# A change to a kernel

A Trainium2 kernel in raw Bass. Each change is traced through the code before it is run; then its result is given, and at the end why.

## The inputs

From the reference program:

~~~python
D_MODEL = 2048
BATCH = 1
SEQ = 512
DEPTH = 1
GRID_W = 64
CTX_LEN = 256
MLA_HEADS = 8
MLA_NOPE = 128
MLA_ROPE = 64
MLA_QK_DIM = MLA_NOPE + MLA_ROPE
MLA_V = 128
MLA_Q_RANK = 512
MLA_KV_RANK = 256
NA_HEADS = 8
NA_HEAD_DIM = 128
NA_KH = 8
NA_KW = 16
MLA_OUT = MLA_HEADS * MLA_V
NA_WIDTH = NA_HEADS * NA_HEAD_DIM
MIX_WIDTH = MLA_OUT + NA_WIDTH
IN_MLA = MLA_Q_RANK + MLA_KV_RANK + MLA_ROPE
IN_WIDTH = IN_MLA + 3 * NA_WIDTH
N_EXPERTS = 16
EC_CAPACITY_FACTOR = 2
D_EXPERT = 1024
ROPE_THETA = 10000.0
EPS = 1e-6
Q_BLOCK = 128
N_MOD = 6
MLA_SCALE = MLA_QK_DIM ** -0.5
NA_SCALE = NA_HEAD_DIM ** -0.5
kernel_name = "hybrid_mla_natten_ec_moe_dit"
_drawn_inputs = setup_inputs
def setup_inputs(seed: int = 0) -> dict:
    key = jax.random.key(seed)
    ks = jax.random.split(key, 32)
    f32 = jnp.float32
    D = D_MODEL
    def nrm(k, shape, scale):
        return jax.random.normal(k, shape, f32) * scale
    def gain(k, shape):
        return 1.0 + 0.02 * jax.random.normal(k, shape, f32)
    return {
        "x": nrm(ks[0], (BATCH, SEQ, D), 1.0),
        "c": nrm(ks[1], (BATCH, D), 1.0),
        "ctx": nrm(ks[2], (BATCH, CTX_LEN, D), 1.0),
        "c_ctx": nrm(ks[3], (D,), 1.0),
        "w_mod": nrm(ks[4], (DEPTH, D, N_MOD * D), 0.5 * D ** -0.5),
        "b_mod": nrm(ks[5], (DEPTH, N_MOD * D), 0.01),
        "g_norm1": gain(ks[6], (DEPTH, D)),
        "w_in": nrm(ks[7], (DEPTH, D, IN_WIDTH), D ** -0.5),
        "g_qa": gain(ks[8], (DEPTH, MLA_Q_RANK)),
        "w_qb": nrm(ks[9], (DEPTH, MLA_Q_RANK, MLA_HEADS * MLA_QK_DIM), MLA_Q_RANK ** -0.5),
        "g_kva": gain(ks[10], (DEPTH, MLA_KV_RANK)),
        "w_kvb": nrm(ks[11], (DEPTH, MLA_KV_RANK, MLA_HEADS * (MLA_NOPE + MLA_V)), MLA_KV_RANK ** -0.5),
        "g_q_mla": gain(ks[12], (DEPTH, MLA_QK_DIM)),
        "g_k_mla": gain(ks[13], (DEPTH, MLA_QK_DIM)),
        "g_q_na": gain(ks[14], (DEPTH, NA_HEAD_DIM)),
        "g_k_na": gain(ks[15], (DEPTH, NA_HEAD_DIM)),
        "rpb_na": nrm(ks[16], (DEPTH, NA_HEADS, 2 * NA_KH - 1, 2 * NA_KW - 1), 0.1),
        "g_out_mla": gain(ks[17], (DEPTH, MLA_OUT)),
        "g_out_na": gain(ks[18], (DEPTH, NA_WIDTH)),
        "w_out": nrm(ks[19], (DEPTH, MIX_WIDTH, D), MIX_WIDTH ** -0.5),
        "g_norm2": gain(ks[20], (DEPTH, D)),
        "w_router": nrm(ks[21], (DEPTH, D, N_EXPERTS), D ** -0.5),
        "w_gate": nrm(ks[22], (DEPTH, N_EXPERTS, D, D_EXPERT), D ** -0.5),
        "w_up": nrm(ks[23], (DEPTH, N_EXPERTS, D, D_EXPERT), D ** -0.5),
        "w_down": nrm(ks[24], (DEPTH, N_EXPERTS, D_EXPERT, D), D_EXPERT ** -0.5),
    }
def setup_inputs(seed=0):
    import zlib
    import numpy as np
    out = dict(_drawn_inputs(seed))
    spreads = {}
    factors = {'b_mod': 3.359,
     'g_norm1': 8.0,
     'g_qa': 8.0,
     'g_kva': 8.0,
     'g_q_mla': 8.0,
     'g_k_mla': 8.0,
     'g_q_na': 8.0,
     'g_k_na': 8.0,
     'rpb_na': 8.0,
     'g_out_mla': 8.0,
     'g_out_na': 8.0,
     'g_norm2': 8.0}
    for name, (base, spread) in spreads.items():
        noise = np.random.default_rng([zlib.crc32(name.encode()), seed]).standard_normal(out[name].shape)
        drawn = base * np.exp(spread * noise) if base else spread * noise
        out[name] = __import__('jax').numpy.asarray(drawn.astype(out[name].dtype))
    for name, factor in factors.items():
        out[name] = (out[name] * factor).astype(out[name].dtype)
    return out
~~~

## The kernel

This version passes the check below. Parts that the changes do not touch are left out, as marked.

~~~python
from contextlib import ExitStack
import numpy as np
import concourse.bass as bass
from concourse import mybir
F32 = mybir.dt.float32
F32R = mybir.dt.float32r
U32 = mybir.dt.uint32
ALU = mybir.AluOpType
ACT = mybir.ActivationFunctionType
AX = mybir.AxisListType
P = 128
D = 2048
KD = D // P
SEQ = 512
CTX = 256
TOK = SEQ + CTX
LT = SEQ // P
AT = TOK // P
GRID_W = 64
ROWS = SEQ // GRID_W
# ... lines 21 to 32 left out
N_EXP = 16
F_EXP = 1024
CAP = 2 * SEQ // N_EXP
# ... lines 36 to 38 left out
NB = 512
MODB = D // NB
NEG = -3.0e38
KF = F_EXP // P
PAIRS = N_EXP // 2
# ... lines 44 to 59 left out
MOD_K = KD // (2 * MODB)
# ... lines 61 to 68 left out
W_KV = 4
W_NA = 8
# ... lines 71 to 206 left out
def out_plan():
# ... lines 208 to 217 left out
    nb = MODB - 1
    return plan + [("x1_turn", nb, LT - 1), ("route", nb, LT - 1), ("soft", 0, LT - 1)]
OUT_PLAN = out_plan()
class Arena:
    def __init__(self, tensor):
        self.tensor = tensor
    def take(self, at, *dims):
        at = int(at)
        n = int(np.prod(dims))
        flat = self.tensor[:, at:at + n]
        if len(dims) == 1:
            return flat
        names = "abc"[:len(dims)]
        sizes = dict(zip(names[1:], dims[1:]))
        return flat.rearrange(f"p ({' '.join(names)}) -> p {' '.join(names)}", **sizes)
def build_layer(nc, t, out):
    ctx = ExitStack()
    with ctx:
# ... lines 236 to 248 left out
        K = 256
        arena = Arena(sb("arena", [P, ARENA_KB * K]))
# ... lines 251 to 321 left out
        junk_d = arena.take(144 * K, NB)
        lgT = arena.take(146 * K, 2, P)
        x1 = arena.take(160 * K, LT, D)
# ... lines 325 to 330 left out
        act_on = [arena.take(16 * SLOT_AT[ACC_SLOTS[0]] * K, F_EXP)] + [arena.take(156 * K, F_EXP)] * (PAIRS - 1)
        xsT = arena.take(144 * K, KD, P)
        y_sb = [arena.take((152 + 2 * i) * K, NB) for i in range(2)]
        y_lo = [own(f"y_lo{i}", (152 + 2 * i) * K, NB) for i in range(2)]
        y_hi = [own(f"y_hi{i}", (156 + 2 * i) * K, NB) for i in range(2)]
        member_1 = arena.take(152 * K, LT, P)
        rows_0 = arena.take(148 * K, HALF)
# ... lines 338 to 343 stand in the diff
            flat = cst[:, at:at + n]
            return flat if len(dims) < 2 else flat.rearrange("p (a b) -> p a b", b=dims[1])
# ... lines 346 to 348 left out
        ident, sel = const("ident"), const("sel")
# ... lines 350 to 354 left out
        ones = sb("ones", [P, P])
        ccol = sb("ccol", [P, 2, KD])
# ... lines 357 to 362 stand in the diff
        mul2 = sb("mul2", [P, KD])
        shift2 = modcol2[:, 0:KD]
        halves = sb("halves", [P, 8])
        brow = sb("brow", [P, NB])
        member = brow[:].rearrange("p (t s) -> p t s", s=P)
        modrow = sb("modrow", [P, NB])
        w_router = const("cos2", KD, N_EXP)
        w_route = const("sin2", KD, N_EXP)
        st = sb("st", [P, 128])
        rope_t = sb("rope_t", [P, 2, ROPE])
        kpe_eps = sb("kpe_eps", [P, AT])
        lbrow = sb("lbrow", [1, N_EXP])
        lbias = sb("lbias", [P, N_EXP])
        logits = sb("logits", [P, LT, N_EXP])
# ... lines 377 to 383 stand in the diff
        rows_rs = [st[:, a:a + 1] for a in (29, 25)]
        x_ms, x_rstd = st[:, 0:AT], st[:, 6:6 + AT]
        qa_ss, qa_ms, qa_rstd = (st[:, a:a + 2] for a in (12, 14, 16))
        b_ss, b_ms, b_rstd = st[:, 18:22], st[:, 22:24], st[:, 24:26]
        n_ss, n_ms, n_rs = (st[:, a:a + 8] for a in (26, 34, 42))
        q_ss, q_ms, q_rs = (st[:, a:a + 8] for a in (50, 58, 66))
        k_ss, k_ms, k_rs = (st[:, a:a + 2] for a in (74, 76, 78))
# ... lines 391 to 394 left out
        e_sum, e_ms, e_rs, e_inv = (st[:, a:a + 4] for a in (0, 4, 8, 20))
        r_mx, r_nmx, r_sum, r_inv = (st[:, a:a + 2] for a in (12, 14, 16, 18))
        SM = ps("SM", [P, 1024])
        SN = ps("SN", [P, 512])
        TM = ps("TM", [P, 1024])
        TN = ps("TN", [P, 512])
        MJ = ps("MJ", [P, 512])
        TR = ps("TR", [P, 512])
# ... lines 403 to 407 left out
        SM2 = [SM[:, c * NB:c * NB + KEYS_2] for c in range(2)]
        SM_KEYS = SM[:].rearrange("p (a b) -> p a b", b=NB)[:, :, 0:KEYS_2]
# ... lines 410 to 415 stand in the diff
        c_step = sem("c_step")
        load_in = [sem(f"load_in{i}") for i in range(4)]
# ... lines 418 to 448 left out
        res_in, router_in = sem("res_in"), sem("router_in")
        y_full, y_free, x1_add = sem("y_full"), sem("y_free"), sem("x1_add")
        route_set, few_full, few_set = sem("route_set"), sem("few_full"), sem("few_set")
        xt_full, xt_free, lg_part, lg_take, lg_full = (sem(n) for n in ("xt_full", "xt_free", "lg_part", "lg_take", "lg_full"))
        e_sqd, e_sumd, e_msd, e_rsd = (sem(n) for n in ("e_sqd", "e_sumd", "e_msd", "e_rsd"))
# ... lines 454 to 459 stand in the diff
        moe_used, blocks_done = sem("moe_used"), sem("blocks_done")
        gate2_full, gate2_set, sum_gated, pay_set = sem("gate2_full"), sem("gate2_set"), sem("sum_gated"), sem("pay_set")
        xt2_full, xt2_free = sem("xt2_full"), sem("xt2_free")
        silu_done, act_done, at2_full, at2_free, y_done = (
            sem(n) for n in ("silu_done", "act_done", "at2_full", "at2_free", "y_done"))
        idx_full, idx_set, x1_out, rows_0_in, rows_1_in, rows_set = (
            sem(n) for n in ("idx_full", "idx_set", "x1_out", "rows_0_in", "rows_1_in", "rows_set"))
        y_high, y_low, mt_full, mt_set, add_full, acc_done = (
            sem(n) for n in ("y_high", "y_low", "mt_full", "mt_set", "add_full", "acc_done"))
# ... lines 469 to 498 left out
        def moe_count(n):
            slots = [moe_slot(m) for m in range(n + 1) if moe_lead(m) == m]
            own_slot = moe_slot(moe_lead(n))
# ... lines 502 to 507 stand in the diff
            def load_w(w):
                if w >= 3:
                    wait_used(sp, w - 3)
                if w < W_KV:
                    src = t["w_qa"][w]
                elif w < W_NA:
                    src = t["w_kv"][w - W_KV]
                else:
                    src = t["w_na"][(w - W_NA) // 4, (w - W_NA) % 4]
                n = src.shape[1]
                sp.dma_start(w_raw[w % 3][:, 0:n], src).then_inc(wr_in[w % 3], 16)
# ... lines 519 to 599 left out
            sp.dma_start(w_router, t["w_router"].rearrange("p (k e) -> p k e", e=N_EXP)).then_inc(router_in, 16)
            sp.dma_start(tri, t["tri"]).then_inc(router_in, 16)
# ... lines 602 to 607 stand in the diff
            moe_load(PRE - 1)
            for p in range(2, 2 * MODB):
                sp.wait_ge(y_full, LT * (p - 1))
                load_w_out(p)
                if p >= 3 and p % 2:
                    nb = p // 2 - 1
                    cols = slice(nb * NB, (nb + 1) * NB)
                    sp.wait_ge(x1_add, LT * (2 * nb + 2))
                    sp.wait_ge(wo_in[p % 2], 16 * (p // 2 + 1))
                    for tile in range(LT):
                        sp.dma_start(x1_block(nb, tile), x1[:, tile, cols]).then_inc(x1_out, 16)
# ... lines 619 to 643 left out
        def _(pe):
# ... lines 645 to 715 left out
            def turn(n):
# ... lines 717 to 719 left out
                if n < LT:
                    src = [norm_q[n % 2][:, i * P:(i + 1) * P] for i in range(4)]
                elif n < Q_ACC:
                    src = [norm_kv[n % 2][:, i * P:(i + 1) * P] for i in range(2)]
                else:
                    src = [na_nrm[n % 2][:, i, :] for i in range(4)]
# ... lines 726 to 852 left out
            def turn_probs(h, u):
# ... lines 854 to 859 left out
                src, dst, chunks = (probs_m, TM, AT) if u % 2 == 0 else (probs_n, TN, 4)
# ... lines 861 to 944 left out
            def keep_clock(n):
                for i in range(n):
                    pe.matmul(TM[:, NB:NB + P], ident[:], ones[:], start=True, stop=True)
# ... lines 948 to 954 left out
            def spread_shift():
                pe.wait_ge(few_set, 1)
                pe.matmul(MJ[:, 160:160 + N_EXP], ones[0:1, :], lbrow[:], start=True, stop=True).then_inc(few_full, 1)
            def turn_aff(tile):
                pe.wait_ge(lg_aff, tile + 1)
                pe.wait_ge(y_free, LT * 2 * MODB - 4)
                if tile >= 2:
                    pe.wait_ge(at_free, tile - 1)
                pe.transpose(AFF[tile % 2][0:N_EXP, 0:P], probs_r[:, tile, 0:N_EXP], ident[:]).then_inc(at_full, 1)
            for kind, a, tile in OUT_PLAN:
# ... lines 965 to 977 left out
                elif kind == "x1_turn":
                    if (a, tile) == (MODB - 1, LT - 1):
                        pe.wait_ge(y_free, LT * 2 * MODB - 1)
                        keep_clock(7)
                    turn_x1(a, tile)
                elif kind == "route":
                    if (a, tile) == (MODB - 1, LT - 1):
                        keep_clock(2)
# ... lines 986 to 1014 stand in the diff
                    if k == KD // 2:
                        pe.wait_ge(rows_set, 1)
                    at = (k - KD // 2) * P
                    pe.transpose((TR, MJ)[k % 2][:, 0:P], rows_0[:, at:at + P], ident[:]).then_inc(xt2_full, 1)
                    return
                for tile in range(LT):
                    mm = pe.matmul((TR, MJ)[k % 2][:, 0:P], x1[:, tile, k * P:(k + 1) * P], member[:, tile, :],
                                   start=(tile == 0), stop=(tile == LT - 1))
# ... lines 1023 to 1028 stand in the diff
                    pe.wait_ge(mt_set, pair)
                pe.wait_ge(xt2_free, 16 * pair + max(4 * (q - 1), 0))
# ... lines 1031 to 1045 left out
            def find_rows(pair):
                if pair:
                    pe.wait_ge(member_set, 2)
                pe.wait_ge(idx_set, pair + 1)
                for tile in range(LT):
                    mm = pe.matmul(SN[:, 0:2], (member, member_1)[pair][:, tile, :], token_no[:, tile, :], start=(tile == 0), stop=(tile == LT - 1))
                mm.then_inc(idx_full, 1)
# ... lines 1053 to 1064 left out
            def spread(pair, b, lo, hi):
                if lo == 0:
                    if b == 0:
                        pe.wait_ge(mt_set, pair + 1)
                    pe.wait_ge(y_low, 4 * pair + b + 1)
                for tile in range(lo, hi):
                    m = 16 * pair + LT * b + tile
                    if m >= 2:
                        pe.wait_ge(acc_done, m - 1)
                    rows, dst = memberT[:, tile * P:(tile + 1) * P], (SN, TN)[m % 2][:]
                    pe.matmul(dst, rows, y_hi[b % 2], start=True, stop=False)
                    pe.matmul(dst, rows, y_lo[b % 2], start=False, stop=True).then_inc(add_full, 1)
            GU = [SM[:, 0:512], SM[:, 512:1024], TM[:, 0:512], TM[:, 512:1024]]
            def gate_up(pair, k):
# ... lines 1079 to 1081 left out
                for b in range(4):
                    if pair and k == 0:
                        pe.wait_ge(y_done, 4 * pair - 3 + b)
                    for e in range(2):
                        mm = pe.matmul(GU[b][64 * e:64 * e + CAP, :], xsT[:, k, 64 * e:64 * e + CAP],
                                       w[:, 2 * (b // 2) + e, (b % 2) * NB:(b % 2 + 1) * NB],
                                       start=(k == 0), stop=(k == KD - 1))
# ... lines 1089 to 1094 stand in the diff
                if j >= 2:
                    pe.wait_ge(gate2_set, j - 1)
                row = slice(P // MOD_GROUP * j, P // MOD_GROUP * j + 1)
                pe.matmul((SN, TN)[j % 2][:], ones[row, :], modrow[row, :], start=True, stop=True).then_inc(gate2_full, 1)
            def turn_act(pair, more):
# ... lines 1100 to 1103 left out
                for q in range(2):
                    pe.wait_ge(act_done, 2 * pair + q + 1)
                    if pair:
                        pe.wait_ge(at2_free, 2 * pair)
                        pe.wait_ge(acc_done, 16 * pair)
# ... lines 1109 to 1126 left out
            for pair in range(PAIRS):
                more = pair + 1 < PAIRS
                for k in range(KD):
                    if pair == 0 and k == 0:
                        gather_first(0)
                        gather_first(1)
                    pe.wait_ge(xt2_free, KD * pair + k + 1)
# ... lines 1134 to 1141 stand in the diff
                        spread_gate2(k // 2 - 2)
                    if k == (12 if pair else 14):
# ... lines 1144 to 1146 left out
                if more:
# ... lines 1148 to 1151 left out
                for i in range(KF):
                    down(pair, i)
                    if more and i == (1 if pair else 0):
                        gather(pair + 1, 2)
                    if more and i == (3 if pair else 0):
                        gather(pair + 1, 3)
                    if more and i == 4:
# ... lines 1159 to 1165 stand in the diff
            sc.dma_start(cst[:, 0:CONSTS], t["consts"]).then_inc(const_in, 16)
            sc.wait_ge(c_in, 16)
            sc.activation(cexp[:], ccol[:], ACT.Exp, scale=-1.0).then_inc(c_step, 1)
# ... lines 1169 to 1174 left out
            def high(w, part=0):
# ... lines 1176 to 1180 left out
                sc.activation(w_hi[w % 2][:, cols], w_raw[w % 3][:, cols], ACT.Copy).then_inc(w_high, 1)
# ... lines 1182 to 1185 left out
            sc.copy(rstd_b[:, SEQ:TOK], TR[:, 0:CTX]).then_inc(rb_copied, 1)
# ... lines 1187 to 1194 left out
            def squares(n):
# ... lines 1196 to 1202 left out
                elif n < Q_ACC:
                    c = 2 * (n % 2)
                    sc.activation(junk_b[:, 0:KV_RANK], bank(n)[:, 0:KV_RANK], ACT.Square, accum_out=b_ss[:, c:c + 1])
                    sc.activation(junk_b[:, KV_RANK:KV_N], bank(n)[:, KV_RANK:KV_N], ACT.Square,
                                  accum_out=b_ss[:, c + 1:c + 2]).then_inc(ss_done, 1)
                else:
                    for i in range(4):
                        last = sc.activation(junk_b[:, i * P:(i + 1) * P], bank(n)[:, i * P:(i + 1) * P], ACT.Square,
                                             accum_out=n_ss[:, 4 * (n % 2) + i:4 * (n % 2) + i + 1])
# ... lines 1212 to 1253 left out
            def square_prep(g, i):
# ... lines 1255 to 1268 left out
                else:
                    sc.activation(junk_m[:, 0:NOPE], m_kv[g % 2][:, i - LT, 0:NOPE], ACT.Square,
                                  accum_out=k_ss[:, i % 2:i % 2 + 1]).then_inc(mj_squared, 1)
# ... lines 1272 to 1295 left out
            def softmax_exp(h, u):
# ... lines 1297 to 1300 left out
                if u % 2 == 0:
                    c = 4 * (h % 2) + tile
                    sc.wait_ge(m_rsd, PREP * h + tile + 1)
                    sc.activation(probs_m.rearrange("p (a b) -> p a b", b=KEYS_2), SM_KEYS, ACT.Exp, bias=nmx[:, 0:1], scale=q_rs[:, c:c + 1],
                                  accum_out=lsum[:, n % 4:n % 4 + 1]).then_inc(exp_done, 1)
# ... lines 1306 to 1318 left out
            def take_out(h, u):
                n, tile, group = UNITS * h + u, u // 2, u % 2
                one = rinv[:, n % 4:n % 4 + 1]
# ... lines 1322 to 1329 left out
                sc.activation(junk_c, o_sb[:, n % 2, :], ACT.Square,
                              accum_out=o_ss[:, LT * group + tile, h:h + 1]).then_inc(o_free, 1)
# ... lines 1332 to 1358 left out
            def router_exp(tile):
                one = slice(tile % 2, tile % 2 + 1)
                sc.wait_ge(lg_step, 3 * tile + 3)
                sc.activation(probs_r[:, tile, 0:N_EXP], logits[:, tile, :], ACT.Exp, bias=r_nmx[:, one],
                              accum_out=r_sum[:, one]).then_inc(lg_exp, 1)
            def take_x1(nb, tile):
# ... lines 1365 to 1375 left out
                sc.activation(junk_d, x1[:, tile, nb * NB:(nb + 1) * NB], ACT.Square,
                              accum_out=e_ss[:, tile, nb:nb + 1]).then_inc(e_sqd, 1)
            for kind, a, tile in OUT_PLAN:
# ... lines 1379 to 1383 left out
                if (kind, a) == ("route", MODB - 1):
                    sc.wait_ge(x1_add, LT * (2 * MODB - 1) + tile + 1)
# ... lines 1386 to 1394 stand in the diff
                sc.wait_ge(y_done, 4 * pair + b + 1)
                sc.copy(y_hi[b % 2], y_sb[b % 2]).then_inc(y_high, 1)
            for pair in range(PAIRS):
                if pair:
                    high_rows(pair - 1, 3)
                if pair == 0:
                    sc.wait_ge(rows_1_in, 32)
                    sc.activation(rows_1, rows_1, ACT.Copy, scale=rows_rs[1]).then_inc(rows_set, 1)
                if pair == PAIRS - 1:
                    for j in range(MODB):
                        sc.wait_ge(sum_gated, 2 * LT * (j + 1))
                        sc.copy(gate2_b[:, j * NB:(j + 1) * NB], (SN, TN)[j % 2][:]).then_inc(gate2_set, 1)
                sc.wait_ge(mt_full, pair + 1)
                sc.copy(memberT, MJ[:]).then_inc(mt_set, 1)
                sc.wait_ge(blocks_done, 2 * pair + 1)
                if pair:
                    sc.wait_ge(at2_full, 2 * pair)
                for b in range(2):
# ... lines 1413 to 1419 stand in the diff
            po.memset(halves[:], -0.5).then_inc(filled, 1)
            po.memset(csil[:], 0.0).then_inc(filled, 1)
            po.memset(brow[:], 0.0).then_inc(filled, 1)
# ... lines 1423 to 1437 left out
            def roots(n):
# ... lines 1439 to 1441 left out
                one = slice(n % 2, n % 2 + 1)
                if n < LT:
                    po.tensor_scalar(qa_ms[:, one], qa_ss[:, one], 1.0 / Q_RANK, EPS, ALU.mult, ALU.add).then_inc(ms_done, 1)
# ... lines 1445 to 1462 left out
            def root_prep(g, i):
                m = PREP * g + i
                po.wait_ge(mj_squared, m + 1)
                if i < LT:
                    one = slice(4 * (g % 2) + i, 4 * (g % 2) + i + 1)
# ... lines 1468 to 1479 left out
                else:
                    one = slice(i % 2, i % 2 + 1)
# ... lines 1482 to 1529 left out
            for tile in range(LT):
                one = slice(tile, tile + 1)
# ... lines 1532 to 1545 left out
        def _(ve):
# ... lines 1547 to 1745 left out
            def row_max(h, u):
# ... lines 1747 to 1756 left out
                else:
# ... lines 1758 to 1762 left out
                    ve.tensor_scalar(biased[:, WIN:WIN + CTX], SN[:, WIN:WIN + CTX], 1.0, None, ALU.mult, ALU.max,
                                     accum_out=mx2[:, 1:2]).then_inc(mx_part, 1)
                    ve.wait_ge(mx_part, 3 * (n // 2) + 3)
                    ve.tensor_scalar(nmx[:, 1:2], mx[:, 1:2], mx2[:, 1:2], -1.0, ALU.max, ALU.mult).then_inc(mx_done, 1)
            def take_turned(h, u):
                n = UNITS * h + u
                ve.wait_ge(exp_done, n + 1)
                one = slice(n % 4, n % 4 + 1)
# ... lines 1771 to 1815 left out
            def residual(p, tile):
                n, group, nb = LT * p + tile, p % 2, p // 2
# ... lines 1818 to 1821 left out
                ve.scalar_tensor_tensor(gated[n % 2], y_bank(n), g_rs[:, LT * group + tile:LT * group + tile + 1], gate1_b[:, cols],
                                        ALU.mult, ALU.mult).then_inc(y_free, 1)
                ve.wait_ge(y_free, n + 1)
                if n >= LT:
                    ve.wait_ge(x1_add, n - LT + 1)
                ve.tensor_tensor(x1[:, tile, cols], x1[:, tile, cols], gated[n % 2], ALU.add).then_inc(x1_add, 1)
# ... lines 1828 to 1832 left out
            def soft(tile):
                a = tile % 2
                one = slice(a, a + 1)
                ve.wait_ge(e_rsd, 2 * tile + 1)
# ... lines 1837 to 1840 left out
                ve.tensor_reduce(r_mx[:, one], logits[:, tile, :], AX.X, ALU.max).then_inc(lg_step, 1)
                ve.wait_ge(lg_step, 3 * tile + 2)
                ve.tensor_scalar(r_nmx[:, one], r_mx[:, one], -1.0, None, ALU.mult).then_inc(lg_step, 1)
            def soft_end(tile):
                a = tile % 2
                one, p = slice(a, a + 1), probs_r[:, tile, 0:N_EXP]
# ... lines 1847 to 1852 stand in the diff
                ve.wait_ge(at_full, tile + 1)
                dst = affT[0:N_EXP, :].rearrange("e (r c) -> e c r", c=GRID_W)[:, n * tile:n * tile + n, :]
                ve.tensor_copy(dst, AFF[tile % 2][0:N_EXP, 0:P].rearrange("e (c r) -> e c r", r=ROWS)).then_inc(at_free, 1)
            def last_squares():
                last = x1[:, LT - 1, D - NB:D]
# ... lines 1858 to 1864 left out
            for kind, a, tile in OUT_PLAN:
                if kind == ("project" if a < 2 * MODB - 1 else "project_end"):
                    residual(a, tile)
                    if (a, tile) == (1, 0):
                        ve.wait_ge(few_full, 1)
                        ve.tensor_copy(lbrow[:], MJ[0:1, 128:128 + N_EXP]).then_inc(few_set, 1)
                    if (a, tile) == (1, 1):
                        ve.wait_ge(few_full, 2)
                        ve.tensor_copy(lbias[:], MJ[:, 160:160 + N_EXP]).then_inc(few_set, 1)
# ... lines 1874 to 1879 left out
                    if a == 2 * MODB - 1 and tile >= 1:
                        if tile == 1:
                            ve.wait_ge(few_set, 2)
                        soft(tile - 1)
                elif kind == "route" and a == MODB - 1:
# ... lines 1885 to 1889 left out
                    if tile >= 2:
                        take_aff(tile - 2)
# ... lines 1892 to 1928 stand in the diff
                                 ALU.is_equal).then_inc(member_set, 1)
            def take_index(pair):
                ve.wait_ge(idx_full, pair + 1)
                ve.tensor_copy(rows_rs[pair], SN[:, 1:2])
                ve.tensor_copy(rows_idx[pair], SN[:, 0:1]).then_inc(idx_set, 1)
            def take_first(k):
                ve.wait_ge(xt2_full, k + 1)
                ve.tensor_scalar(xsT[:, k, :], (TR, MJ)[k % 2][:, 0:P], mul2[:, k:k + 1], shift2[:, k:k + 1],
                                 ALU.mult, ALU.add).then_inc(xt2_free, 1)
            def take_xsT(pair, q):
                ve.wait_ge(xt2_full, KD + 4 * (pair - 1) + q + 1)
                src = (TR, MJ)[q % 2]
# ... lines 1941 to 1949 left out
            def scaled_rows(pair, b):
                ve.wait_ge(moe_used, PIECES * pair + KD + 2 * b + 2)
                src = (SM, TM)[b // 2][:, (b % 2) * NB:(b % 2 + 1) * NB]
                if pair < PAIRS - 1:
                    ve.tensor_scalar(y_sb[b % 2], src, g_now[:, pair % 2:pair % 2 + 1], None, ALU.mult).then_inc(y_done, 1)
                    return
                ve.scalar_tensor_tensor(y_sb[b % 2], src, g_now[:, pair % 2:pair % 2 + 1], gate2_b[:, b * NB:(b + 1) * NB],
                                        ALU.mult, ALU.mult).then_inc(y_done, 1)
            def low_rows(pair, b):
                ve.wait_ge(y_high, 4 * pair + b + 1)
                ve.tensor_tensor(y_lo[b % 2], y_sb[b % 2], y_hi[b % 2].bitcast(F32), ALU.subtract).then_inc(y_low, 1)
            def accumulate(pair, b, lo, hi):
                cols = slice(b * NB, (b + 1) * NB)
# ... lines 1963 to 1968 stand in the diff
                    else:
                        ve.wait_ge(acc_done, m - 15)
                        ve.tensor_tensor(dst, dst, src, ALU.add).then_inc(acc_done, 1)
# ... lines 1972 to 1978 stand in the diff
                    dst, done = acc[tile][:, cols], 2 * (LT * j + tile)
                    ve.wait_ge(acc_done, 16 * (PAIRS - 2) + LT * j + tile + 1)
                    ve.tensor_tensor(dst, dst, (SN, TN)[j % 2][:], ALU.mult).then_inc(sum_gated, 1)
                    ve.wait_ge(sum_gated, done + 1)
                    ve.scalar_tensor_tensor(dst, x1[:, tile, cols], e_inv[:, tile:tile + 1], dst, ALU.mult, ALU.add).then_inc(sum_gated, 1)
# ... lines 1984 to 1996 stand in the diff
                more = pair + 1 < PAIRS
                if pair:
                    accumulate(pair - 1, 3, 0, LT)
                if not more:
# ... lines 2001 to 2004 left out
                for b in range(2):
# ... lines 2006 to 2011 left out
                    ve.tensor_tensor(act_on[pair][:, cols], TM[:, cols], act_on[pair][:, cols], ALU.mult).then_inc(act_done, 1)
                for q in range(2):
                    ve.wait_ge(at2_full, 2 * pair + q + 1)
                    ve.tensor_copy(actT[:, 4 * q:4 * q + 4, :], (SN, TN)[q][:].rearrange("p (a b) -> p a b", b=P)).then_inc(at2_free, 1)
# ... lines 2016 to 2037 left out
                low_rows(pair, 2)
# ... lines 2039 to 2045 stand in the diff
               ("bcol", 2 * KD), ("bcol2", 2 * KD))
CONSTS = sum(n for _, n in CONST_SIZES)
CONSTS_KEPT = P + CAP + 2 * LT
# ... lines 2049 to 2051 left out
COLUMN_ORDER = np.arange(SEQ).reshape(ROWS, GRID_W).T.reshape(-1)
# ... lines 2053 to 2087 left out
def laid_out(inputs):
# ... lines 2089 to 2103 left out
    qb = to_rows(g["w_qb"].reshape(Q_RANK, HEADS, QK).swapaxes(0, 1), HEADS)
    kvb = to_rows(g["w_kvb"].reshape(KV_RANK, HEADS, NOPE + VD).swapaxes(0, 1), HEADS)
    gate, up = (g[k].reshape(PAIRS, 2, KD, P, F_EXP) for k in ("w_gate", "w_up"))
    gate_up = np.concatenate([gate, up], axis=1).transpose(0, 2, 3, 1, 4).reshape(PAIRS, KD, P, 2 * D)
    down = g["w_down"].reshape(PAIRS, 2, 2, 4, P, MODB, NB).transpose(0, 5, 2, 4, 3, 1, 6).reshape(PAIRS, KF, P, 2 * D)
    pieces = np.concatenate([gate_up, down], axis=1).reshape(PAIRS * PIECES, P, 2 * D)
# ... lines 2110 to 2115 stand in the diff
        "w_mod": to_rows(w_mod.reshape(D, 6 * MODB, NB).swapaxes(0, 1), 6 * MODB, 4),
        "b_mod": np.asarray(inputs["b_mod"]),
        "w_qa": to_rows(w_in[:, :Q_RANK], 4),
        "w_kv": to_rows(w_in[:, Q_RANK:IN_MLA], 4),
        "w_na": to_rows(w_in[:, IN_MLA:].reshape(D, N_BLOCKS, NB).swapaxes(0, 1), N_BLOCKS, 4),
# ... lines 2121 to 2138 left out
~~~

## The check

Each version is built for the chip and then run in the instruction-level simulator with its race detector on. The run must end, and the outputs must be finite and agree with the reference within bounds. A version can fail by a data race, a semaphore race, a deadlock, NaN or inf, wrong values, a read of memory that it has not written, or a refusal by the build. The simulator fills memory that was never written with NaN and refuses most reads of bytes that still belong to an earlier tile.

## Change 1, to the kernel above

~~~diff
--- before.py
+++ after.py
@@ -338,6 +338,8 @@
         rows_1 = arena.take(152 * K, D)
         picked = arena.take(156 * K, SEQ)[0:N_EXP]
         tri = arena.take(159 * K, P)
+        lead_mask = arena.take(148 * K, LT, SEQ)
+        junk_lead = [arena.take((144 + 2 * i) * K, SEQ) for i in range(2)]
         cst = sb("cst", [P, CONSTS + 2 * KD * 2 + UNITS * HEADS])
         def const(name, *dims):
             at, n = CONST_AT[name]
@@ -357,6 +359,7 @@
         cexp = sb("cexp", [P, 2, KD])
         csil = sb("csil", [P, KD, 32])
         memberT = nc.alloc_sbuf_tensor_at("memberT", [P, SEQ], F32R, offset=nc.sbuf_base - 4 * KD * 32)[:]
+        affT = nc.alloc_sbuf_tensor_at("affT", [P, SEQ], F32, offset=nc.sbuf_base - 4 * KD * 32)[:]
         q_lo[HEADS - 1] = nc.alloc_sbuf_tensor_at("q_lo_7", [P, SEQ], F32R, offset=nc.sbuf_base - 4 * KD * 32)[:]
         mul1 = sb("mul1", [P, KD, 2])
         modcol2 = sb("modcol2", [P, 2 * KD])
@@ -377,7 +380,7 @@
         probs_r = sb("probs_r", [P, LT, N_EXP])
         picked_t = logits
         slot_t = rope_t[:, 0, :].rearrange("p (a b) -> p a b", b=N_EXP)
-        affT = brow
+        lead_p, lead_rank, lead_t, lead_slot = (st[:, a:a + 2 * LT].rearrange("p (a b) -> p a b", b=2) for a in (30, 38, 46, 54))
         topv = arena.take(158 * K, CAP)[0:N_EXP]
         g_now = st[:, 26:28]
         rows_idx = [st[:, a:a + 1].bitcast(U32) for a in (28, 24)]
@@ -410,6 +413,7 @@
         MODBANK, RSTD_BANK = (POOL6[4], POOL6[5]), POOL6[3]
         AFF = [POOL6[0], POOL6[1]]
         LOGITS = [a[:, 256:256 + N_EXP] for a in AFF]
+        LEAD = (TM[:, 0:SEQ], TN[:])
         O = (TM[:, 768:768 + VD], TN[:, 0:VD])
         OT = (TM[:, 896:896 + P], TN[:, P:2 * P])
         c_in, const_in, filled = (sem(n) for n in ("c_in", "const_in", "filled"))
@@ -454,6 +458,10 @@
         lg_step, lg_exp, lg_rec, lg_aff, at_full, at_free = (
             sem(n) for n in ("lg_step", "lg_exp", "lg_rec", "lg_aff", "at_full", "at_free"))
         out_done = sem("out_done")
+        LEAD_FROM = 2
+        RANKED = LEAD_FROM + LT + 2 * LT
+        REST_FROM = RANKED + 2
+        ALL_FROM = LEAD_FROM + LT + 1
         top_step, x1_scaled = sem("top_step"), sem("x1_scaled")
         member_set, ix_full = sem("member_set"), sem("ix_full")
         moe_in = [sem(f"moe_in{i}") for i in range(PRE - 4)] + load_in
@@ -502,6 +510,7 @@
             return 16 * (slots.count(own_slot) + (own_slot >= PRE - 4))
         def moe_piece(n):
             return t["w_first"][n] if n < TWOS.start else t["w_last"][n - TWOS.stop]
+        LAST_SUM = (SM[:, 0:NB], SM[:, NB:2 * NB], SN[:], TN[:])
         block = ctx.enter_context(nc.Block())
         @block.sync
         def _(sp):
@@ -602,6 +611,8 @@
             sp.wait_ge(ot_full, UNITS * HEADS)
             sp.wait_ge(o_free, UNITS * HEADS)
             sp.dma_start(x1[:], t["tokens"].rearrange("(t p) n -> p t n", p=P)).then_inc(res_in, 16)
+            sp.wait_ge(router_in, 32)
+            sp.dma_start(lead_mask, t["lead_mask"].rearrange("p (t n) -> p t n", n=SEQ)).then_inc(router_in, 16)
             def moe_load(n):
                 sp.dma_start(moe_row[moe_slot(n)], moe_piece(n)).then_inc(moe_in[moe_slot(n)], 16)
             sp.wait_ge(tr_free, PREP * HEADS)
@@ -986,29 +997,47 @@
                     route(a, tile)
                 elif kind == "soft" and tile >= 2:
                     turn_aff(tile - 2)
+            def spread_lead(tile):
+                pe.wait_ge(few_set, LEAD_FROM + tile + 1)
+                if tile == 0:
+                    pe.wait_ge(y_free, LT * 2 * MODB)
+                for e in range(2):
+                    mm = pe.transpose(LEAD[e][:, tile * P:(tile + 1) * P], lead_p[:, tile, e:e + 1].broadcast_to([P, P]), ident[:])
+                mm.then_inc(few_full, 1)
+            def count_lead():
+                pe.wait_ge(few_set, RANKED + 1)
+                flat = lead_t.rearrange("p a b -> p (a b)")
+                for i in range(LT):
+                    mm = pe.matmul(SN[:, 2 * i:2 * LT], ones[:] if i else tri[:], flat[:, 0:2 * (LT - i)], start=(i == 0), stop=(i == LT - 1))
+                mm.then_inc(few_full, 1)
+            def turn_picked():
+                pe.wait_ge(few_set, REST_FROM + 1)
+                for tile in range(LT):
+                    mm = pe.transpose(SN[:, tile * N_EXP:(tile + 1) * N_EXP], picked[:, tile * P:(tile + 1) * P], ident[0:N_EXP, 0:N_EXP])
+                mm.then_inc(few_full, 1)
+            def count_picked():
+                pe.wait_ge(few_set, REST_FROM + 2)
+                flat = picked_t[:].rearrange("p a b -> p (a b)")
+                for i in range(LT):
+                    mm = pe.matmul(TN[:, i * N_EXP:LT * N_EXP], ones[:] if i else tri[:], flat[:, 0:(LT - i) * N_EXP],
+                                   start=(i == 0), stop=(i == LT - 1))
+                mm.then_inc(few_full, 1)
             join_logits(LT - 1)
-            keep_clock(4)
+            spread_lead(0)
+            spread_lead(1)
             turn_aff(LT - 2)
-            keep_clock(7)
+            spread_lead(2)
+            keep_clock(5)
+            spread_lead(3)
             turn_aff(LT - 1)
-            keep_clock(56)
-            pe.wait_ge(few_set, 3)
-            for tile in range(LT):
-                mm = pe.transpose(SN[:, tile * N_EXP:(tile + 1) * N_EXP], picked[:, tile * P:(tile + 1) * P], ident[0:N_EXP, 0:N_EXP])
-            mm.then_inc(few_full, 1)
-            keep_clock(1)
-            pe.wait_ge(few_set, 4)
-            pe.wait_ge(router_in, 32)
-            flat = picked_t[:].rearrange("p a b -> p (a b)")
-            for i in range(LT):
-                mm = pe.matmul(TN[:, i * N_EXP:LT * N_EXP], ones[:] if i else tri[:], flat[:, 0:(LT - i) * N_EXP],
-                               start=(i == 0), stop=(i == LT - 1))
-            mm.then_inc(few_full, 1)
+            keep_clock(48)
+            count_lead()
             keep_clock(4)
             def gather_first(k):
                 if k == 0:
                     pe.wait_ge(member_set, 1)
-                    pe.wait_ge(x1_scaled, LT)
+                if k in (0, 4):
+                    pe.wait_ge(x1_scaled, LT * (k // 4 + 1))
                 if k >= 2:
                     pe.wait_ge(xt2_free, k - 1)
                 if k >= KD // 2:
@@ -1023,6 +1052,8 @@
                 mm.then_inc(xt2_full, 1)
             def gather(pair, q):
                 if q == 0:
+                    if pair == 2:
+                        pe.wait_ge(x1_scaled, LT * MODB)
                     pe.wait_ge(member_set, pair + 2)
                     pe.wait_ge(pay_set, 2 * pair)
                 if q == 1:
@@ -1089,6 +1120,13 @@
                     if k == KD - 1 and b in (1, 2):
                         mm.then_inc(blocks_done, 1)
                 mm.then_inc(moe_used, 1)
+            def spread_last():
+                pe.wait_ge(y_done, 4 * PAIRS)
+                for tile in range(LT):
+                    if tile >= 2:
+                        pe.wait_ge(acc_done, 16 * (PAIRS - 1) + LT * (MODB - 2) + tile + 1)
+                    pe.matmul(LAST_SUM[tile], memberT[:, tile * P:(tile + 1) * P].bitcast(F32), y_sb[(MODB - 1) % 2],
+                              start=True, stop=True).then_inc(add_full, 1)
             def spread_gate2(j):
                 if j == 0:
                     pe.wait_ge(acc_done, 16 * (PAIRS - 1))
@@ -1134,8 +1172,14 @@
                     gate_up(pair, k)
                     if pair == 0 and k + 2 < KD:
                         gather_first(k + 2)
-                    if pair == 0 and k in (0, 2):
-                        find_rows(k // 2)
+                    if pair == 0 and k == 0:
+                        find_rows(0)
+                    if pair == 0 and k == 5:
+                        turn_picked()
+                    if pair == 0 and k == 6:
+                        count_picked()
+                    if pair == 0 and k == 7:
+                        find_rows(1)
                     if pair and k in (1, 2):
                         spread(pair - 1, 3, 2 * k - 2, 2 * k)
                     if not more and k in (4, 6, 8, 10):
@@ -1159,7 +1203,7 @@
                         rows_of(pair + 1)
                     if i >= 2:
                         spread(pair, i // 2 - 1, 2 * (i % 2), 2 * (i % 2) + 2)
-            spread(PAIRS - 1, 3, 0, LT)
+            spread_last()
         @block.scalar
         def _(sc):
             sc.dma_start(ccol[:], t["c_col"].rearrange("p (a b) -> p a b", b=KD)).then_inc(c_in, 16)
@@ -1386,9 +1430,11 @@
                     sc.dma_start(x1_block(MODB - 1, tile), x1[:, tile, D - NB:D]).then_inc(x1_out, 16)
             router_exp(LT - 1)
             sc.wait_ge(x1_out, 16 * LT * MODB)
-            for tile in range(LT):
-                sc.wait_ge(e_rsd, 2 * tile + 1)
-                sc.activation(x1[:, tile, :], x1[:, tile, :], ACT.Copy, scale=e_rs[:, tile:tile + 1]).then_inc(x1_scaled, 1)
+            sc.wait_ge(e_rsd, 2 * LT)
+            for nb in range(MODB):
+                cols = slice(nb * NB, (nb + 1) * NB)
+                for tile in range(LT):
+                    sc.activation(x1[:, tile, cols], x1[:, tile, cols], ACT.Copy, scale=e_rs[:, tile:tile + 1]).then_inc(x1_scaled, 1)
             sc.wait_ge(rows_0_in, 16)
             sc.activation(rows_0, rows_0, ACT.Copy, scale=rows_rs[0]).then_inc(rows_set, 1)
             def high_rows(pair, b):
@@ -1413,7 +1459,6 @@
                     sc.activation(act_on[pair][:, b * NB:(b + 1) * NB], SM[:, b * NB:(b + 1) * NB], ACT.Silu).then_inc(silu_done, 1)
                 for b in range(3):
                     high_rows(pair, b)
-            high_rows(PAIRS - 1, 3)
         @block.gpsimd
         def _(po):
             po.memset(ones[:], 1.0).then_inc(filled, 1)
@@ -1847,6 +1892,8 @@
                 ve.wait_ge(lg_exp, tile + 1)
                 ve.reciprocal(r_inv[:, one], r_sum[:, one]).then_inc(lg_rec, 1)
                 ve.wait_ge(lg_rec, tile + 1)
+                ve.tensor_scalar(lead_p[:, tile, :], probs_r[:, tile, 0:2], r_inv[:, one], 2.0 ** 60, ALU.mult, ALU.mult).then_inc(few_set, 1)
+                ve.wait_ge(few_set, LEAD_FROM + tile + 1)
                 ve.tensor_scalar(p, p, r_inv[:, one], None, ALU.mult).then_inc(lg_aff, 1)
             def take_aff(tile):
                 n = P // ROWS
@@ -1892,37 +1939,58 @@
             soft(LT - 1)
             take_aff(LT - 2)
             soft_end(LT - 1)
-            take_aff(LT - 1)
-            ve.wait_ge(at_free, LT)
+            ve.wait_ge(router_in, 48)
+            for e in range(2):
+                for tile in range(LT):
+                    n = LT * e + tile
+                    if n == 0:
+                        ve.wait_ge(few_full, LEAD_FROM + LT)
+                    if n >= 2:
+                        ve.wait_ge(few_set, LEAD_FROM + LT + n - 1)
+                    ve.scalar_tensor_tensor(junk_lead[n % 2], LEAD[e], lead_p[:, tile, e:e + 1], lead_mask[:, tile, :], ALU.subtract, ALU.is_gt,
+                                            accum_out=lead_rank[:, tile, e:e + 1]).then_inc(few_set, 1)
+                    if (e, tile) == (0, 0):
+                        take_aff(LT - 1)
+            ve.wait_ge(few_set, RANKED)
+            ve.tensor_scalar(lead_t, lead_rank, float(CAP), None, ALU.is_lt).then_inc(few_set, 1)
+            ve.wait_ge(few_full, ALL_FROM)
+            ve.tensor_tensor(lead_slot, SN[:, 0:2 * LT].rearrange("p (a b) -> p a b", b=2), lead_t, ALU.mult).then_inc(few_set, 1)
+            ve.wait_ge(few_set, REST_FROM)
             scores_e = affT[0:N_EXP, :]
-            for r in range(CAP // 8):
+            def top_eight(r):
                 eight = slice(8 * r, 8 * r + 8)
-                if r:
+                if r == 0:
+                    ve.wait_ge(at_free, LT)
+                else:
                     ve.wait_ge(top_step, 2 * r)
                 ve.max(topv[:, eight], scores_e).then_inc(top_step, 1)
                 ve.wait_ge(top_step, 2 * r + 1)
                 ve.match_replace(scores_e, topv[:, eight], scores_e, -1.0).then_inc(top_step, 1)
-            ve.wait_ge(top_step, 2 * CAP // 8)
-            ve.tensor_scalar(picked.rearrange("e (c r) -> e c r", r=ROWS), scores_e.rearrange("e (r c) -> e c r", c=GRID_W), -1.0, None,
-                             ALU.is_equal).then_inc(few_set, 1)
-            ve.wait_ge(few_full, 3)
-            ve.tensor_copy(picked_t[:], SN[:, 0:LT * N_EXP].rearrange("p (a b) -> p a b", b=N_EXP)).then_inc(few_set, 1)
-            ve.wait_ge(few_full, 4)
-            ve.wait_ge(few_set, 4)
-            ve.tensor_tensor(slot_t[:], TN[:, 0:LT * N_EXP].rearrange("p (a b) -> p a b", b=N_EXP), picked_t[:],
-                             ALU.mult).then_inc(few_set, 1)
-            ve.wait_ge(few_set, 5)
+            def pick():
+                ve.wait_ge(top_step, 2 * CAP // 8)
+                ve.tensor_scalar(picked.rearrange("e (c r) -> e c r", r=ROWS), scores_e.rearrange("e (r c) -> e c r", c=GRID_W), -1.0, None,
+                                 ALU.is_equal).then_inc(few_set, 1)
+            def take_picked():
+                ve.wait_ge(few_full, ALL_FROM + 1)
+                ve.tensor_copy(picked_t[:], SN[:, 0:LT * N_EXP].rearrange("p (a b) -> p a b", b=N_EXP)).then_inc(few_set, 1)
+            def take_slots():
+                ve.wait_ge(few_full, ALL_FROM + 2)
+                ve.wait_ge(few_set, REST_FROM + 2)
+                ve.tensor_tensor(slot_t[:], TN[:, 0:LT * N_EXP].rearrange("p (a b) -> p a b", b=N_EXP), picked_t[:],
+                                 ALU.mult).then_inc(few_set, 1)
+                ve.wait_ge(few_set, REST_FROM + 3)
             def members(pair):
                 if pair:
                     ve.wait_ge(ix_full, pair)
                     ve.wait_ge(mt_full, pair)
                 ve.tensor_tensor(member.rearrange("p t (e s) -> p t e s", s=CAP),
                                  slot_no.unsqueeze(1).unsqueeze(1).broadcast_to([P, LT, 2, CAP]),
-                                 slot_t[:, :, 2 * pair:2 * pair + 2].unsqueeze(3).broadcast_to([P, LT, 2, CAP]),
+                                 (slot_t[:, :, 2 * pair:2 * pair + 2] if pair else lead_slot).unsqueeze(3).broadcast_to([P, LT, 2, CAP]),
                                  ALU.is_equal).then_inc(member_set, 1)
-            def members_ahead():
+            def add_scales():
                 ve.wait_ge(e_rsd, 2 * LT)
                 ve.tensor_copy(token_no[:, :, 1], e_rs).then_inc(idx_set, 1)
+            def members_ahead():
                 ve.tensor_tensor(member_1.rearrange("p t (e s) -> p t e s", s=CAP),
                                  slot_no.unsqueeze(1).unsqueeze(1).broadcast_to([P, LT, 2, CAP]),
                                  slot_t[:, :, 2:4].unsqueeze(3).broadcast_to([P, LT, 2, CAP]),
@@ -1963,6 +2031,8 @@
                 for tile in range(lo, hi):
                     m = 16 * pair + LT * b + tile
                     src, dst = (SN, TN)[m % 2][:], acc[tile][:, cols]
+                    if m >= 16 * PAIRS - LT:
+                        src = LAST_SUM[tile]
                     ve.wait_ge(add_full, m + 1)
                     if pair == 0:
                         ve.tensor_copy(dst, src).then_inc(acc_done, 1)
@@ -1972,7 +2042,7 @@
             def gate_sum(j):
                 cols = slice(j * NB, (j + 1) * NB)
                 if j == 0:
-                    ve.wait_ge(x1_scaled, LT)
+                    ve.wait_ge(x1_scaled, LT * MODB)
                     ve.wait_ge(e_rsd, 2 * LT)
                 ve.wait_ge(gate2_full, j + 1)
                 for tile in range(LT):
@@ -1984,13 +2054,25 @@
             members(0)
             take_first(0)
             take_first(1)
-            members_ahead()
+            add_scales()
+            top_eight(0)
             take_first(2)
             take_index(0)
-            for k in range(3, 5):
+            top_eight(1)
+            for k in range(3, 6):
                 take_first(k)
+                top_eight(2 * k - 4)
+                top_eight(2 * k - 3)
+            pick()
+            take_first(6)
+            take_first(7)
+            take_picked()
+            take_first(8)
+            take_slots()
+            members_ahead()
+            take_first(9)
             take_index(1)
-            for k in range(5, KD):
+            for k in range(10, KD):
                 take_first(k)
             take_rows(0)
             for pair in range(PAIRS):
@@ -2039,7 +2121,8 @@
                 accumulate(pair, 2, 0, 2)
                 scaled_rows(pair, 3)
                 accumulate(pair, 2, 2, LT)
-                low_rows(pair, 3)
+                if more:
+                    low_rows(pair, 3)
             accumulate(PAIRS - 1, 3, 0, LT)
 CONST_SIZES = (("ident", P), ("slot_no", CAP), ("token_no", 2 * LT), ("cos2", LT * ROPE), ("sin2", LT * ROPE), ("sel", N_EXP), ("g1", KD), ("g2", KD), ("gqa", Q_RANK // P),
                ("gkva", KV_RANK // P), ("gq_b", QK), ("gkt_b", ROPE), ("gk_nope", 1), ("gq_nope", 1), ("gqn", 1), ("gkn", 1), ("gout", KD),
@@ -2110,6 +2193,8 @@
     return {
         "tokens": x,
         "tri": np.triu(np.ones((P, P), dtype=np.float32)),
+        "lead_mask": np.where(COLUMN_ORDER[None, None, :] < COLUMN_ORDER.reshape(LT, P).T[:, :, None], np.float32(-1e-30),
+                              np.float32(0)).reshape(P, LT * SEQ),
         "tokens_t": to_rows(tokens.T, 4),
         "c_col": np.concatenate([columns(np.asarray(inputs["c"])[0]), columns(inputs["c_ctx"])], axis=1),
         "consts": np.concatenate([consts[n].astype(np.float32) for n, _ in CONST_SIZES], axis=1),
~~~

### Trace

**Step 1. Hunks, in order.**
- Arena: `lead_mask` 148..156 KiB, `junk_lead` 144..146 and 146..148.
- `affT` moves from `brow` to the `csil` bytes, shared with `memberT` and `q_lo_7`.
- `st` columns 30..61 become `lead_p`, `lead_rank`, `lead_t`, `lead_slot`.
- `LEAD` is TM's first bank and TN; constants for `few_set`/`few_full`; `LAST_SUM` is SM's two banks, SN, TN.
- SP: wait `router_in` 32, then load `lead_mask` (third increment).
- PE: `spread_lead`, `count_lead`, `turn_picked`, `count_picked`; `gather_first` waits at k 0 and 4; `gather` waits at pair 2; `spread_last`; new places in the pair-0 loop.
- ACT: `x1` scaled by column block, 16 increments; `high_rows(PAIRS - 1, 3)` removed.
- VE: `lead_p` in `soft_end`; eight rank operations; `top_eight`, `pick`, `take_picked`, `take_slots` interleaved with `take_first`; last `low_rows` skipped.
- Host: `lead_mask` data.

**Step 2. `few_set`.** Two increments come first (`lbrow`, `lbias`). `soft_end(0..3)` gives 3..6, the ranks n=0..7 give 7..14 = RANKED, `lead_t` 15, `lead_slot` 16 = REST_FROM, `pick` 17, `take_picked` 18, `take_slots` 19. PE waits 3+tile, 15, 17, 18. Each matches, and VectorE alone increments.

**Step 3. `few_full`.** 2 before; `spread_lead` gives 3..6; `count_lead` 7 = ALL_FROM; `turn_picked` 8; `count_picked` 9. The VE waits 6, 7, 8, 9 agree.

**Step 4. Same-engine hazards.** Junk reuse: n=2 waits `few_set` 7 (n=0 done), n=7 waits 12 (n=5 done). `lead_t` waits 14 for all ranks. `lead_slot` reads `lead_t` after `few_full` 7, which PE gives only after `few_set` 15. `members(0)` follows the wait for 16. `r_inv` is covered by `lg_rec`. Does the in-place write of `p` overtake the read for `lead_p`? `ve.wait_ge(few_set, LEAD_FROM + tile + 1)` stands between them.

**Step 5. Rank arithmetic.** The transpose of a broadcast column puts token j's score in column j on every partition. The test is `s_j - s_p > mask`, with mask -1e-30 where j has the lower grid index and otherwise 0. A tie counts only for a lower index, and self gives 0 > 0, false. The factor 2^60 keeps meaningful differences far above 1e-30. `lead_mask[p, t, n]` compares `COLUMN_ORDER[n]` with that of position 128t+p, matching the (c r) to (r c) turn in `take_aff`. Rank below 64 selects CAP tokens. That `accum_out` of `scalar_tensor_tensor` adds is not settled by the printed lines; the Trainium skill does not say. Operands: one PSUM tensor, one SBUF tensor, one pointer scalar, which is legal for VectorE.

**Step 6. `count_lead`.** i=0 writes SN[:,0:8] with `tri` and start; i=1 adds `flat[:,0:6]` to columns 2..7; i=3 adds two columns to 6..7. Only the first has start, and it covers all eight columns: an inclusive prefix in position order. The PE wait `router_in` 32 is removed; is `tri` still ordered? VE waits `router_in` 48 before the ranks, and `few_set` 15 carries that to PE. SP waited for 32 before the third load, so 48 means that all three landed.

**Step 7. PSUM.** `spread_lead(0)` waits `y_free` 32, all residual reads. `keep_clock` writes TM's second bank while VE reads the first. `turn_aff` writes AFF; POOL6 is left out, but the old waits `y_free` 28 and 31 are consistent with AFF outside TM's first bank and TN. `gate_up(0, 0)` writes TM after `member_set` 1, past all LEAD reads. SN: `lead_slot` read, then `find_rows(0)` after `idx_set` 1; `take_index(0)` read, then `turn_picked` after `few_set` 17; `take_picked` read, then `find_rows(1)` after `member_set` 2. Every handover is closed.

**Step 8. Deadlock in the tail.** PE: `spread_lead(0)`, `(1)`, `turn_aff(2)`, `(2)`, `(3)`, `turn_aff(3)`. VE: `take_aff(2)`, `soft_end(3)`, rank 0, `take_aff(3)`. `turn_aff(2)` precedes the wait for `few_set` 6, so `take_aff(2)` can run. `turn_aff(3)` needs `lg_aff` 4, which `soft_end(3)` gives before rank 0, and `at_free` only up to 2. No cycle.

**Step 9. Deadlock in pair 0.** k=0: `find_rows(0)` needs `idx_set` 1, given by `add_scales` after `take_first(1)`; both transposes were issued. k=2 issues `gather_first(4)`, `x1_scaled` 8. k=5: waits `xt2_free` 6, issues 7, then `turn_picked` needs `pick`, which follows `take_first(5)` and rounds 6, 7. k=6: issues 8, then `count_picked` needs `take_picked`, after `take_first(7)`. k=7: issues 9, then `find_rows(1)` needs `members_ahead`, after `take_first(8)` and `take_slots` (`few_full` 9, from k=6). `take_index(1)` follows `take_first(9)`. k=15 needs `take_first(15)`, issued at k=13. `gather_first(8)` needs `rows_set` 1, whose index came at `take_index(0)`. All advance. Rounds are 0, 1, 2..7; `top_step` reaches 16.

**Step 10. SBUF reuse.** `junk_lead[1]` over `lgT`: `few_full` 6 follows `join_logits(LT - 1)`. `junk_lead[0]` over `junk_d`: `lg_exp` 4 is later on ACT than every square; ScalarE is strict FIFO in the Trainium skill's page on PSUM. `rows_0` and `xsT` replace the mask after the ranks. `member_1` at 152..154 likewise. `rows_1` covers `picked`, `topv` and `tri`; its index exists only after `find_rows(1)`, later than both PE reads. What held 148..156 when SP loads the mask, and whether the lines left out hold more users of `st` 30..61 than the printed `n_ss` to `q_ms`, are not shown.

**Step 11. `affT` against `memberT`.** Could ACT copy `memberT` during the rounds? It waits `mt_full` 1; the turn's place is left out, the k=14 branch being the likely one. There PE has waited for `xt2_free` 15, after `pick`. ACT also waits for `rows_1_in` 32 and `rows_set` first, and that gather needs `take_index(1)`, after `pick`. The second chain closes it, whatever the place of the turn.

**Step 12. x1 scaling.** k=0 needs block 0 (4), k=4 block 1 (8); k>=8 uses `rows_0`, whose scaling follows all 16. `gate_sum` waits 16. `e_rsd` 8 covers the scales.

**Step 13. `spread_last`.** `y_done` 32 follows the reads of SM, so tiles 0, 1 may write it. Tile 2 waits `acc_done` 123 (m=122 out of SN), tile 3 waits 124 (m=123 out of TN). `add_full` gives 125..128 for m=124..127, and `m >= 124` picks `LAST_SUM`. `y_sb[1]` is b=3, and both operands are read as F32, so no high/low split is needed. `spread(7, 2)` needs `y_low` 31 and `y_high` 31 exists; nothing printed waits for 32.

**Step 14. Weighing.** No printed line yields a fault. The riskiest new access is `affT` on the `memberT` bytes, closed by `sc.wait_ge(rows_1_in, 32)` before the copy. What remains is the unseen layout under the mask and `st` 30..61, and the accumulate rule. The forecast is a pass.

Verdict before the run: it passes the check (chance of passing: 79 in 100).

### Result

The version passed the check. It also gave the right result on a Trainium2 chip.

## Why change 1 passed

A near version failed with a data race:

~~~text
RaceCondition: Single-core race (core 0)
WRITE(probs_r) without proper synchronization with prior op READ(probs_r) which is DVE instruction #1301, but this WRITE is only synchronized with DVE instructions through #1300.
Prior Instruction I-15979 : DVE TensorScalarPtr wait:S[lg_rec]>=1 out=[dt.float32@st_set+30:[[128, 128], [1, 2]]] in=[dt.float32@probs_r_set:[[64, 128], [1, 2]], dt.float32@st_set+18:[[128, 128], [1, 1]], 1152921504606847000] op0=AluOpType.mult reverse0=False op1=AluOpType.mult reverse1=False apply_transpose=False is_tensor_scalar_addr=False is_scalar_tensor_tensor=False is_tensor_tensor_scan=False negate_second_output=False  update:S[few_set]++1
[cut]
~~~

From that version to this one:

~~~diff
--- before.py
+++ after.py
@@ -340,4 +340,5 @@
         tri = arena.take(159 * K, P)
         lead_mask = arena.take(148 * K, LT, SEQ)
+        junk_lead = [arena.take((144 + 2 * i) * K, SEQ) for i in range(2)]
         cst = sb("cst", [P, CONSTS + 2 * KD * 2 + UNITS * HEADS])
         def const(name, *dims):
@@ -1893,4 +1894,5 @@
                 ve.wait_ge(lg_rec, tile + 1)
                 ve.tensor_scalar(lead_p[:, tile, :], probs_r[:, tile, 0:2], r_inv[:, one], 2.0 ** 60, ALU.mult, ALU.mult).then_inc(few_set, 1)
+                ve.wait_ge(few_set, LEAD_FROM + tile + 1)
                 ve.tensor_scalar(p, p, r_inv[:, one], None, ALU.mult).then_inc(lg_aff, 1)
             def take_aff(tile):
@@ -1941,6 +1943,10 @@
             for e in range(2):
                 for tile in range(LT):
-                    ve.wait_ge(few_full, LEAD_FROM + LT)
-                    ve.scalar_tensor_tensor(junk_d, LEAD[e], lead_p[:, tile, e:e + 1], lead_mask[:, tile, :], ALU.subtract, ALU.is_gt,
+                    n = LT * e + tile
+                    if n == 0:
+                        ve.wait_ge(few_full, LEAD_FROM + LT)
+                    if n >= 2:
+                        ve.wait_ge(few_set, LEAD_FROM + LT + n - 1)
+                    ve.scalar_tensor_tensor(junk_lead[n % 2], LEAD[e], lead_p[:, tile, e:e + 1], lead_mask[:, tile, :], ALU.subtract, ALU.is_gt,
                                             accum_out=lead_rank[:, tile, e:e + 1]).then_inc(few_set, 1)
                     if (e, tile) == (0, 0):
~~~

The place most easily broken is `soft_end`, where one VectorE instruction reads `probs_r[:, tile, 0:2]` to make `lead_p` and the next rewrites `p`, which is `probs_r[:, tile, 0:N_EXP]`, in place. Both have the reciprocal behind them through `lg_rec`, but that says nothing about the read just issued. `ve.wait_ge(few_set, LEAD_FROM + tile + 1)` closes it: for tile 0 it waits for 3, the increment that the read itself makes.

The near version lacks that wait. Its message names the READ as DVE #1301, a `TensorScalarPtr` with `wait:S[lg_rec]>=1`, factor 1152921504606847000 (2^60) and `update:S[few_set]++1`. That is the `lead_p` instruction of tile 0. The WRITE is synchronized only through #1300. It is not printed as an instruction, but the in-place scaling of `p` is the likely one, since the wait before it is what was added.

The deciding rule, as the message shows it for VectorE: a write after a read of the same bytes by an earlier VectorE instruction needs a semaphore wait that covers the read, or an explicit drain between them. The Trainium skill's VectorE page measures the read-after-write hazard and says that an instruction not held may start early. It does not measure this write-after-read, so the near version's effect on a chip is unclear, and no chip run of it is shown.

The trace in hindsight. The forecast was right. Step 4 decided it: it asked whether the in-place write of `p` could overtake the read for `lead_p`, and closed it with the very line the near version lacked. Two phrases are wrong, without effect on the verdict. Step 11 says that ACT waits for `rows_set`; the code waits for `rows_1_in` 32 only, and the scaling of `rows_1` then increments `rows_set`. Step 9 calls `gather_first(0)` and `gather_first(1)` transposes; for k below 8 they are matmuls with `member`.

Recounted: `few_set` 14, 15, 16, 17, 18, 19; `few_full` 6 to 9; `top_step` 16; `acc_done` 123 and 124; `add_full` 125 to 128.

Step 5 left the adding by `accum_out` open, and step 10 left what lay under `lead_mask` and in `st` columns 30 to 61. The pass, in the simulator and on the chip, settles both for this kernel. Step 7 inferred where POOL6 lies, and step 11 guessed the place of the member turn but closed on a second chain that does not need it.

To carry over. When a new VectorE read is put just before an existing in-place write of the same bytes, check that the write waits for an increment that covers the new read, such as the read's own, or has an explicit drain before it; a wait for the producer that both share does not order them.
